# Start-up reordering of the first query and key projections, PE warm-up matmuls, and a Sqrt-based final token norm

A Trainium2 kernel in Tile, reviewed for correctness before it was run.

## The reference

~~~python
import jax, jax.numpy as jnp
from jax import lax
import numpy as np
D_MODEL = 1024
BATCH = 1
SEQ = 512
DEPTH = 2
RET_HEADS = 4
RET_DK = 128
RET_DV = 256
RET_QK = RET_HEADS * RET_DK
RET_V = RET_HEADS * RET_DV
RET_CHUNK = 128
ROPE_BASE = 10000.0
SB_HEADS = 8
SB_DH = 64
SB_W = SB_HEADS * SB_DH
SB_BLOCK = 128
FF = ((8 * D_MODEL + 3 * 256 - 1) // (3 * 256)) * 256
NORM_EPS = 1e-6
IN_SPLITS = (RET_QK, RET_QK, RET_V, RET_V, SB_W, SB_W, SB_W, D_MODEL, D_MODEL)
IN_COLS = sum(IN_SPLITS)
kernel_name = "hybrid_retention_stickbreaking_gated"
def _rmsnorm(x, g):
    x32 = x.astype(jnp.float32)
    y = x32 * lax.rsqrt(jnp.mean(x32 * x32, axis=-1, keepdims=True) + NORM_EPS)
    return (y * g.astype(jnp.float32)).astype(x.dtype)
def _split_cols(p):
    offs = np.cumsum(IN_SPLITS)[:-1].tolist()
    return jnp.split(p, offs, axis=-1)
def _rope(x):
    S, d = x.shape[1], x.shape[-1]
    half = d // 2
    pos = jnp.arange(S, dtype=jnp.float32)
    inv = 1.0 / (ROPE_BASE ** (jnp.arange(half, dtype=jnp.float32) / half))
    ang = pos[:, None] * inv[None, :]
    cos = jnp.cos(ang)[None, :, None, :]
    sin = jnp.sin(ang)[None, :, None, :]
    x32 = x.astype(jnp.float32)
    x1, x2 = x32[..., :half], x32[..., half:]
    return jnp.concatenate([x1 * cos - x2 * sin, x1 * sin + x2 * cos], axis=-1)
def _retention_chunkwise(q, k, v):
    B, S, H, DK = q.shape
    DV = v.shape[-1]
    C = RET_CHUNK
    N = S // C
    log_g = jnp.log1p(-jnp.exp2(-5.0 - jnp.arange(H, dtype=jnp.float32)))
    q = q.reshape(B, N, C, H, DK)
    k = k.reshape(B, N, C, H, DK)
    v = v.reshape(B, N, C, H, DV)
    i = jnp.arange(C, dtype=jnp.float32)
    diff = i[:, None] - i[None, :]
    dec = jnp.where(diff[None] >= 0,
                    jnp.exp(log_g[:, None, None] * jnp.maximum(diff, 0.0)[None]), 0.0)
    scores = jnp.einsum('bnihd,bnjhd->bnhij', q, k) * dec[None, None]
    o_intra = jnp.einsum('bnhij,bnjhe->bnihe', scores, v)
    k_dec = jnp.exp(log_g[:, None] * (C - 1.0 - i)[None, :])
    kv = jnp.einsum('bnjhd,hj,bnjhe->nbhde', k, k_dec, v)
    chunk_dec = jnp.exp(log_g * C)[None, :, None, None]
    def step(R, kv_n):
        return chunk_dec * R + kv_n, R
    _, R_prev = lax.scan(step, jnp.zeros((B, H, DK, DV), jnp.float32), kv)
    q_dec = jnp.exp(log_g[:, None] * (i + 1.0)[None, :])
    o_cross = jnp.einsum('bnihd,nbhde,hi->bnihe', q, R_prev, q_dec)
    return (o_intra + o_cross).reshape(B, S, H, DV)
def _head_norm(y):
    mu = jnp.mean(y, axis=-1, keepdims=True)
    var = jnp.mean(jnp.square(y - mu), axis=-1, keepdims=True)
    return (y - mu) * lax.rsqrt(var + NORM_EPS)
def _stick_breaking(q, k, v):
    B, S, H, d = q.shape
    scale = d ** -0.5
    outs = []
    for blk in range(S // SB_BLOCK):
        start, end = blk * SB_BLOCK, (blk + 1) * SB_BLOCK
        qb = q[:, start:end]
        kk = k[:, :end]
        vv = v[:, :end]
        z = jnp.einsum('bqhd,bkhd->bhqk', qb, kk).astype(jnp.float32) * scale
        q_pos = start + jnp.arange(SB_BLOCK)
        k_pos = jnp.arange(end)
        mask = (k_pos[None, :] < q_pos[:, None])[None, None]
        log_beta = jax.nn.log_sigmoid(z)
        log_one_minus = jnp.where(mask, jax.nn.log_sigmoid(-z), 0.0)
        suffix = lax.cumsum(log_one_minus, axis=3, reverse=True) - log_one_minus
        A = jnp.where(mask, jnp.exp(log_beta + suffix), 0.0)
        outs.append(jnp.einsum('bhqk,bkhd->bqhd', A.astype(v.dtype), vv))
    return jnp.concatenate(outs, axis=1)
def _mixer(h, w_in, w_ret_o, w_sb_o, w_out):
    B, S, _ = h.shape
    proj = jnp.einsum('bsd,df->bsf', h, w_in)
    rq, rk, rv, rg, sq, sk, sv, gr, gs = _split_cols(proj)
    rq = _rope(rq.reshape(B, S, RET_HEADS, RET_DK))
    rk = _rope(rk.reshape(B, S, RET_HEADS, RET_DK)) * (RET_DK ** -0.5)
    rv = rv.reshape(B, S, RET_HEADS, RET_DV).astype(jnp.float32)
    ret = _head_norm(_retention_chunkwise(rq, rk, rv)).reshape(B, S, RET_V).astype(h.dtype)
    ret = ret * jax.nn.silu(rg)
    ret = jnp.einsum('bsv,vd->bsd', ret, w_ret_o)
    sb = _stick_breaking(sq.reshape(B, S, SB_HEADS, SB_DH),
                         sk.reshape(B, S, SB_HEADS, SB_DH),
                         sv.reshape(B, S, SB_HEADS, SB_DH)).reshape(B, S, SB_W)
    sb = jnp.einsum('bsv,vd->bsd', sb, w_sb_o)
    merged = jax.nn.sigmoid(gr) * ret + jax.nn.sigmoid(gs) * sb
    return jnp.einsum('bsd,de->bse', merged, w_out)
def _swiglu(h, w_gate_up, w_down):
    gu = jnp.einsum('bsd,df->bsf', h, w_gate_up)
    g, u = gu[..., :FF], gu[..., FF:]
    return jnp.einsum('bsf,fd->bsd', jax.nn.silu(g) * u, w_down)
def setup_inputs(seed: int = 0) -> dict:
    key = jax.random.key(seed)
    ks = jax.random.split(key, 10)
    f32 = jnp.float32
    def w(k, shape, fan_in):
        return jax.random.normal(k, shape, f32) * (fan_in ** -0.5)
    return {
        "x": jax.random.normal(ks[0], (BATCH, SEQ, D_MODEL), f32),
        "norm_mix": 1.0 + 0.02 * jax.random.normal(ks[1], (DEPTH, D_MODEL), f32),
        "w_in": w(ks[2], (DEPTH, D_MODEL, IN_COLS), D_MODEL),
        "w_ret_o": w(ks[3], (DEPTH, RET_V, D_MODEL), RET_V),
        "w_sb_o": w(ks[4], (DEPTH, SB_W, D_MODEL), SB_W),
        "w_out": w(ks[5], (DEPTH, D_MODEL, D_MODEL), D_MODEL),
        "norm_ffn": 1.0 + 0.02 * jax.random.normal(ks[6], (DEPTH, D_MODEL), f32),
        "w_gate_up": w(ks[7], (DEPTH, D_MODEL, 2 * FF), D_MODEL),
        "w_down": w(ks[8], (DEPTH, FF, D_MODEL), FF),
        "norm_final": 1.0 + 0.02 * jax.random.normal(ks[9], (D_MODEL,), f32),
    }
def reference(x, norm_mix, w_in, w_ret_o, w_sb_o, w_out, norm_ffn, w_gate_up, w_down, norm_final):
    h = x
    for layer in range(DEPTH):
        hn = _rmsnorm(h, norm_mix[layer])
        h = h + _mixer(hn, w_in[layer], w_ret_o[layer], w_sb_o[layer], w_out[layer])
        hn = _rmsnorm(h, norm_ffn[layer])
        h = h + _swiglu(hn, w_gate_up[layer], w_down[layer])
    return _rmsnorm(h, norm_final)
_drawn_inputs = setup_inputs
def setup_inputs(seed=0):
    import zlib
    import numpy as np
    out = dict(_drawn_inputs(seed))
    spreads = {}
    factors = {'norm_ffn': 2.759, 'norm_final': 2.853}
    for name, (base, spread) in spreads.items():
        noise = np.random.default_rng([zlib.crc32(name.encode()), seed]).standard_normal(out[name].shape)
        drawn = base * np.exp(spread * noise) if base else spread * noise
        out[name] = __import__('jax').numpy.asarray(drawn.astype(out[name].dtype))
    for name, factor in factors.items():
        out[name] = (out[name] * factor).astype(out[name].dtype)
    return out
~~~

## The kernel before

This version passed the check below.

~~~python
from contextlib import ExitStack
import numpy as np
import concourse.bass as bass
import concourse.tile as tile
from concourse import mybir
from concourse._compat import with_exitstack
F32 = mybir.dt.float32
F32R = mybir.dt.float32r
I32 = mybir.dt.int32
BF16 = mybir.dt.bfloat16
AF = mybir.ActivationFunctionType
ALU = mybir.AluOpType
P = 128
D = 1024
T = 512
L = 2
KC = D // P
NT = T // P
RH, DK, DV = 4, 128, 256
SH, SD = 8, 64
FF = 2816
NF = FF // P
EPS = 1e-6
NEG = -1e30
ORDER = "S0 A0 B0 C0 S1 T0 U0+A1 V0+B1 C1 S2 T1 U1+A2 V1+B2 C2 S3 T2 U2+A3 V2+B3 C3 -0 T3 U3 V3"
DOWN = [(0, 8), (8, 15), (15, 22)]
class Trunk:
    def __init__(self, ctx, tc):
        self.tc, self.nc = tc, tc.nc
        pool = lambda name, bufs, **k: ctx.enter_context(tc.tile_pool(name=name, bufs=bufs, **k))
        self.const = pool("const", 1)
        self.wp = pool("wp", 3)
        self.low = pool("low", 33)
        self.rawp = pool("rawp", 3)
        self.res = pool("res", 1)
        self.sm = pool("sm", 2)
        self.slots = pool("slots", 39)
        self.psg = pool("psg", 4, space=bass.MemoryType.PSUM)
        self.psa = pool("psa", 4, space=bass.MemoryType.PSUM)
    def unit(self, src, n=1024):
        nc = self.nc
        raw = self.rawp.tile([P, 1024], F32, name="raw", tag="raw")
        with self.tc.issue_after(self.last_load):
            nc.sync.dma_start(out=raw[:, :n], in_=src)
        hi = self.wp.tile([P, 1024], F32R, name="whi", tag="whi")
        nc.scalar.activation(hi[:, :n], raw[:, :n], AF.Copy)
        lo = self.wp.tile([P, 1024], F32R, name="wlo", tag="wlo")
        nc.vector.tensor_tensor(out=lo[:, :n], in0=raw[:, :n], in1=hi[:, :n], op=ALU.subtract)
        return hi, lo
    def slot(self, name, dt=F32, low=False):
        return (self.low if low else self.slots).tile([P, T], dt, name=name, tag="low" if low else "slot")
    def bank(self):
        return self.psg.tile([P, T], F32, name="g", tag="g")
    def abank(self):
        return self.psa.tile([P, T], F32, name="a", tag="a")
    def mm3(self, out, ah, al, bh, bl, start, stop):
        mm = self.nc.tensor.matmul
        mm(out, lhsT=ah, rhs=bh, start=start, stop=False)
        mm(out, lhsT=ah, rhs=bl, start=False, stop=False)
        mm(out, lhsT=al, rhs=bh, start=False, stop=stop)
    def feature_tile(self, src, xs, ps=None, first=True, last=True, off=0):
        n = len(xs)
        hi, lo = self.unit(src, n * P) if not isinstance(src, tuple) else src
        if ps is None:
            ps = self.bank()
        for c, (xh, xl) in enumerate(xs):
            s = slice(off + c * P, off + (c + 1) * P)
            self.mm3(ps, hi[:, s], lo[:, s], xh, xl, first and c == 0, last and c == n - 1)
        return ps
    def token_tiles(self, srcs, xs, beside):
        ps = [self.bank() for _ in range(NT)]
        for u, src in enumerate(srcs):
            hi, lo = self.unit(src)
            for t in range(NT):
                for c in range(2):
                    xh, xl = xs[2 * u + c]
                    ts, s = slice(t * P, (t + 1) * P), slice(c * T, (c + 1) * T)
                    first, last = u == 0 and c == 0, u == KC // 2 - 1 and c == 1
                    self.mm3_swapped(ps[t], xh[:, ts], xl[:, ts], hi[:, s], lo[:, s], first, last)
            if u < len(srcs) - 1:
                beside()
        return ps
    def mm3_swapped(self, out, ah, al, bh, bl, start, stop):
        mm = self.nc.tensor.matmul
        mm(out, lhsT=ah, rhs=bh, start=start, stop=False)
        mm(out, lhsT=al, rhs=bh, start=False, stop=False)
        mm(out, lhsT=ah, rhs=bl, start=False, stop=stop)
    def rsqrt(self, v, new, on_act=False):
        nc = self.nc
        a, y = new("rs_a"), new("rs_y")
        yi = y.bitcast(I32)
        nc.vector.tensor_single_scalar(out=yi, in_=v.bitcast(I32), scalar=1, op=ALU.logical_shift_right)
        nc.vector.tensor_scalar(out=yi, in0=yi, scalar1=-1, scalar2=0x5F3759DF, op0=ALU.mult, op1=ALU.add)
        for _ in range(3):
            if on_act:
                nc.scalar.activation(a, y, AF.Square)
            else:
                nc.vector.tensor_tensor(out=a, in0=y, in1=y, op=ALU.mult)
            nc.vector.scalar_tensor_tensor(out=a, in0=a, scalar=-0.5, in1=v, op0=ALU.mult, op1=ALU.mult)
            nc.vector.scalar_tensor_tensor(out=y, in0=a, scalar=1.5, in1=y, op0=ALU.add, op1=ALU.mult)
        return y
    def rms_rows(self, acc, width, on_act=True):
        ps = self.abank()
        for i, part in enumerate(self.split(acc, "acc")):
            self.nc.tensor.matmul(ps, lhsT=self.onesr, rhs=part, start=i == 0, stop=i == 1)
        v = self.slot("rs_v")
        self.nc.vector.tensor_scalar(out=v, in0=ps, scalar1=1.0 / width, scalar2=EPS, op0=ALU.mult, op1=ALU.add)
        return self.rsqrt(v, self.slot, on_act)
    def rms_tokens(self, accs, width, ts=range(NT)):
        n = len(ts)
        ps = self.bank()
        for j, t in enumerate(ts):
            for i, acc in enumerate(accs):
                self.nc.tensor.matmul(ps[:, j : j + 1], lhsT=acc[:, t * P : (t + 1) * P], rhs=self.ones[:, 0:1], start=i == 0, stop=i == len(accs) - 1)
        v = self.sm.tile([P, NT], F32, name="rs_v", tag="rs_v")[:, :n]
        self.nc.vector.tensor_scalar(out=v, in0=ps[:, :n], scalar1=1.0 / width, scalar2=EPS, op0=ALU.mult, op1=ALU.add)
        return self.rsqrt(v, lambda name: self.sm.tile([P, NT], F32, name=name, tag=name)[:, :n])
    def start_norm(self, which):
        self.norm_col = which
        self.acc = None
        self.xs = []
    def feed(self, c, square=True):
        nc, x, g = self.nc, self.x[c], self.norms[:, self.norm_col * KC + c : self.norm_col * KC + c + 1]
        xh = self.slot("xh", F32R, True)
        nc.scalar.activation(xh, x, AF.Copy, scale=g)
        xl = self.slot("xl", F32R, True)
        nc.vector.scalar_tensor_tensor(out=xl, in0=x, scalar=g, in1=xh, op0=ALU.mult, op1=ALU.subtract)
        self.xs.append((xh, xl))
        if square:
            self.square(c)
    def load_start(self, xT, norms, wf):
        nc = self.nc
        self.first = {}
        self.tc.keep_in_program_order(nc.scalar.preload_act_table_set("natural_log_exp_and_others"))
        def load(t, src):
            self.last_load = self.tc.keep_in_program_order(nc.sync.dma_start(out=t, in_=src)).ins
        def half(i, k):
            raw, hi, lo = self.slot("raw"), self.slot("whi", F32R), self.slot("wlo", F32R)
            load(raw, wf[8 + i][:, k * T : (k + 1) * T])
            nc.scalar.activation(hi, raw, AF.Copy)
            nc.vector.tensor_tensor(out=lo, in0=raw, in1=hi, op=ALU.subtract)
            self.first[i, k] = hi, lo
        self.start_norm(0)
        nc.scalar.dma_start(out=self.norms, in_=norms)
        for c in range(KC):
            load(self.x[c], xT[c * P : (c + 1) * P, :])
            self.feed(c, square=False)
            if c % 4 == 0:
                half(0, c // 4)
                half(1, c // 4)
            elif c % 4 == 1:
                half(2, c // 4)
                half(3, c // 4)
        for c in range(KC):
            self.square(c)
    def first_tiles(self):
        ps = [self.bank() for _ in range(4)]
        for c, (xh, xl) in enumerate(self.xs):
            for i in range(4):
                hi, lo = self.first[i, c // 4]
                s = slice(c % 4 * P, (c % 4 + 1) * P)
                self.mm3(ps[i], hi[:, s], lo[:, s], xh, xl, c == 0, c == KC - 1)
            if c == 4:
                rb = self.rms_rows(self.acc, D, on_act=False)
        return ps, rb
    def square(self, c):
        nc, x = self.nc, self.x[c]
        if self.acc is None:
            self.acc = self.sm.tile([P, T], F32, name="acc", tag="acc", bufs=1)
            nc.scalar.activation(self.acc, x, AF.Square)
        else:
            sq = self.sm.tile([P, T], F32, name="sq", tag="sq", bufs=2)
            nc.scalar.activation(sq, x, AF.Square)
            nc.gpsimd.tensor_tensor(out=self.acc, in0=self.acc, in1=sq, op=ALU.add)
    def split(self, src, name, low=False):
        nc = self.nc
        h, l = self.slot(name + "_h", F32R, low), self.slot(name + "_l", F32R, low)
        nc.scalar.activation(h, src, AF.Copy)
        nc.vector.tensor_tensor(out=l, in0=src, in1=h, op=ALU.subtract)
        return h, l
    def mixer(self, wf, wt, wsb, wro, wout, tabs, dec):
        nc, xs, slot = self.nc, self.xs, self.slot
        if self.first:
            first, rb = self.first_tiles()
        else:
            first = [self.feature_tile(wf[8], xs)]
            rb = self.rms_rows(self.acc, D)
        def scaled(u, name):
            ps = self.feature_tile(wf[u], xs)
            t = slot(name)
            nc.vector.tensor_tensor(out=t, in0=ps, in1=rb, op=ALU.mult)
            return t
        s_q, s_k = [], []
        for i in range(4):
            ps = first[i] if i < len(first) else self.feature_tile(wf[8 + i], xs)
            t = slot("sq")
            if self.first:
                nc.scalar.activation(t, ps, AF.Copy)
                ps = t
            nc.vector.scalar_tensor_tensor(out=t, in0=ps, scalar=SD**-0.5, in1=rb, op0=ALU.mult, op1=ALU.mult)
            s_q.append(t)
        self.first = None
        for i in range(4):
            s_k.append(scaled(12 + i, "sk"))
        s_v = []
        cosr, sinr = slot("cosr"), slot("sinr")
        for i, t in enumerate((cosr, sinr)):
            nc.scalar.dma_start(out=t, in_=tabs[i])
            nc.vector.tensor_tensor(out=t, in0=t, in1=rb, op=ALU.mult)
        qk = {}
        def rope(which, pr):
            u = which * 4 + pr * 2
            a = self.feature_tile(wf[u], xs)
            beside()
            b = self.feature_tile(wf[u + 1], xs)
            t = [slot("rt") for _ in range(4)]
            for ti, (s, tab) in zip(t, ((a, cosr), (b, sinr), (a, sinr), (b, cosr))):
                nc.vector.tensor_tensor(out=ti, in0=s, in1=tab, op=ALU.mult)
            for j in range(2):
                dst, s = slot("qk"), slice(64 * j, 64 * j + 64)
                nc.vector.tensor_tensor(out=dst[0:64, :], in0=t[0][s, :], in1=t[1][s, :], op=ALU.subtract)
                nc.vector.tensor_tensor(out=dst[64:128, :], in0=t[2][s, :], in1=t[3][s, :], op=ALU.add)
                qk[which, 2 * pr + j] = dst
            beside()
        vc = {}
        def values(half):
            ps = self.token_tiles([wt[half * 4 + i] for i in range(4)], xs, beside)
            for t in range(NT):
                v, (h, l) = slot("v"), (slot("vc_h", F32R, True), slot("vc_l", F32R, True))
                vc[t, half] = h, l
                for j in range(2):
                    c = slice(j * DV, (j + 1) * DV)
                    s = self.sm.tile([P, 1], F32, name="vs", tag="vs")
                    nc.scalar.activation(v[:, c], ps[t][:, c], AF.Copy, scale=ytok[:, t : t + 1], accum_out=s)
                    m = self.sm.tile([P, 1], F32, name="vm", tag="vm")
                    nc.vector.tensor_single_scalar(out=m, in_=s, scalar=-1.0 / DV, op=ALU.mult)
                    nc.scalar.activation(h[:, c], v[:, c], AF.Identity, bias=m)
                    nc.vector.scalar_tensor_tensor(out=l[:, c], in0=v[:, c], scalar=m, in1=h[:, c], op0=ALU.add, op1=ALU.subtract)
        sbx = []
        if self.norm_col:
            self.tc.keep_in_program_order(nc.scalar.preload_act_table_set("natural_log_exp_and_others"))
        ops = {}
        def stacked(pr):
            q, k = s_q[pr], s_k[pr]
            ops[pr] = []
            for j in range(2):
                m, o = slice(64 * j, 64 * j + 64), slice(64 - 64 * j, 128 - 64 * j)
                qq, kk, kl = slot("qq", F32R), slot("kk", F32R), slot("kl", F32R)
                nc.scalar.activation(kk[m, :], k[m, :], AF.Copy)
                nc.scalar.activation(qq[m, :], q[m, :], AF.Copy)
                nc.vector.tensor_tensor(out=qq[o, :], in0=q[m, :], in1=qq[m, :], op=ALU.subtract)
                nc.scalar.activation(kk[o, :], k[m, :], AF.Copy)
                for r in (m, o):
                    nc.vector.tensor_tensor(out=kl[r, :], in0=k[m, :], in1=kk[m, :], op=ALU.subtract)
                ops[pr].append((qq, kk, kl))
        at, cx = {}, {}
        def stick_weights(pr, kind):
            for j in range(2):
                parts = {"A": [(3, 0)], "B": [(2, 0)], "C": [(1, 0), (0, 256)]}[kind]
                n = T if kind == "A" else T - P
                zb = self.abank()
                z = zb[:, :n]
                qq, kk, kl = ops[pr][j]
                for i, o in parts:
                    w, qs = (i + 1) * P, slice(i * P, (i + 1) * P)
                    u = max(w, 2 * P)
                    nc.tensor.matmul(zb[:, o : o + u], lhsT=qq[:, qs], rhs=kk[:, :u], start=True, stop=False, skip_group_check=True)
                    nc.tensor.matmul(zb[:, o : o + u], lhsT=qq[:, qs], rhs=kl[:, :u], start=False, stop=True, skip_group_check=True)
                    cx[pr, j, i] = (kind, j, o)
                w, s = slot("w")[:, :n], slot("z")[:, :n]
                nc.scalar.activation(w, z, AF.Abs)
                nc.scalar.activation(w, w, AF.Exp, scale=-1.0)
                nc.scalar.activation(w, w, AF.Ln, bias=1.0)
                nc.vector.scalar_tensor_tensor(out=w, in0=z, scalar=0.0, in1=w, op0=ALU.max, op1=ALU.add)
                for i, o in parts:
                    e = o + (i + 1) * P
                    keep = self.keep[:, T - (i + 1) * P :]
                    nc.vector.tensor_tensor_scan(out=s[:, o:e][:, ::-1], data0=keep[:, ::-1], data1=w[:, o:e][:, ::-1], initial=NEG, op0=ALU.mult, op1=ALU.subtract)
                nc.vector.tensor_tensor(out=s, in0=z, in1=s, op=ALU.add)
                self.last_exp = nc.scalar.activation(s, s, AF.Exp).ins
                at[pr, kind, j] = s
        place = {}
        def stick_turn(pr, second):
            groups = [("M", [(0, 2, 0), (1, 2, 256)]), ("L0", [(0, 1, 0), (0, 3, 384)]), ("L1", [(1, 1, 0), (1, 3, 384)]), ("K0", [(0, 0, 0)]), ("K1", [(1, 0, 0)])]
            for name, parts in groups[3:] if second else groups[:3]:
                ps, t = self.abank(), slot("at")
                for j, kb, o in parts:
                    for i in range(kb, NT):
                        kind, _, zo = cx[pr, j, i]
                        nc.tensor.transpose(out=ps[:, o + (i - kb) * P : o + (i - kb + 1) * P], in_=at[pr, kind, j][:, zo + kb * P : zo + (kb + 1) * P], identity=self.ident)
                    place[pr, j, kb] = t[:, o : o + (NT - kb) * P]
                if name[0] == "K":
                    nc.vector.tensor_copy(t, ps)
                else:
                    nc.scalar.activation(t, ps, AF.Copy)
        def stick_values(pr):
            o = self.abank()
            for kb in range(NT):
                for j in range(2):
                    h = 2 * pr + j
                    nc.tensor.matmul(o[64 * j : 64 * j + 64, kb * P :], lhsT=s_v[kb][:, h * SD : (h + 1) * SD], rhs=place[pr, j, kb], start=kb == 0, stop=kb == NT - 1)
            sbx.append(self.split(o, "sb"))
        ro, sqs = {}, []
        parts, ret = {}, {}
        def retention_split(h):
            parts[h] = [self.split(qk[i, h], "rqk") for i in range(2)]
        def retention_weights(h):
            q, k = qk[0, h], qk[1, h]
            (qh, ql), (kh, kl) = parts[h]
            at = ret[h] = []
            for j in range(NT):
                n, o = T - j * P, 0 if j < NT - 1 else P
                ps, ks = self.abank()[:, :n], slice(j * P, (j + 1) * P)
                if o:
                    nc.tensor.matmul(ps, lhsT=k[:, ks], rhs=q[:, j * P :], start=True, stop=True)
                else:
                    self.mm3(ps, kh[:, ks], kl[:, ks], qh[:, j * P :], ql[:, j * P :], True, True)
                a, ah, al = slot("sc"), slot("sc_h", F32R), slot("sc_l", F32R)
                nc.vector.tensor_tensor(out=a[:, o : o + n], in0=ps, in1=self.dec[h][:, :n], op=ALU.mult)
                if o:
                    nc.gpsimd.memset(a[:, :o], 0.0)
                ah, al, a = (t[:, : o + n] for t in (ah, al, a))
                nc.scalar.activation(ah, a, AF.Copy)
                nc.vector.tensor_tensor(out=al, in0=a, in1=ah, op=ALU.subtract)
                at.append((T - o - n, ah, al))
        def retention_values(h):
            sq2 = []
            for e in range(2):
                ps = self.abank()
                for j, (o, ah, al) in enumerate(ret[h]):
                    c = slice((h % 2) * DV + e * P, (h % 2) * DV + (e + 1) * P)
                    vh, vl = vc[j, h // 2]
                    self.mm3(ps[:, o:], vh[:, c], vl[:, c], ah, al, j == 0, j == NT - 1)
                o, s = slot("ro"), slot("rsq")
                nc.scalar.activation(o, ps, AF.Copy)
                nc.scalar.activation(s, ps, AF.Square)
                ro[2 * h + e] = o
                sq2.append(s)
            nc.gpsimd.tensor_tensor(out=sq2[0], in0=sq2[0], in1=sq2[1], op=ALU.add)
            sqs.append(sq2[0])
        def pieces():
            for steps in ORDER.split():
                for step in steps.split("+"):
                    kind, pr = step[0], int(step[1])
                    if kind == "S":
                        stacked(pr)
                    elif kind in "TU":
                        stick_turn(pr, kind == "U")
                    elif kind == "V":
                        stick_values(pr)
                    elif kind in "ABC":
                        stick_weights(pr, kind)
                yield
        ytok = self.sm.tile([P, NT], F32, name="ytok", tag="ytok")
        ps = self.abank()
        for t in range(NT):
            nc.tensor.transpose(out=ps[:, t * P : (t + 1) * P], in_=rb[:, t * P : (t + 1) * P], identity=self.ident)
        nc.vector.tensor_copy(ytok, ps[:, ::P])
        todo = pieces()
        beside = lambda: next(todo, None)
        ps = self.token_tiles([wt[8 + i] for i in range(4)], xs, beside)
        for t in range(NT):
            v = slot("sv")
            nc.scalar.activation(v, ps[t], AF.Copy, scale=ytok[:, t : t + 1])
            s_v.append(v)
        beside()
        for which in range(2):
            for pr in range(2):
                rope(which, pr)
        for half in range(2):
            values(half)
            beside()
        retention_split(0)
        self.dec = [slot("dec") for _ in range(RH)]
        for h in range(RH):
            nc.scalar.dma_start(out=self.dec[h], in_=dec[h])
        rg, rbh, retx = [], [], []
        def gate(j):
            s = slot("sig")
            with self.tc.issue_after(self.last_exp):
                nc.scalar.activation(s, rg[j], AF.Sigmoid)
            nc.vector.tensor_tensor(out=ro[j], in0=ro[j], in1=rg[j], op=ALU.mult)
            nc.vector.tensor_tensor(out=s, in0=s, in1=rbh[j // 2], op=ALU.mult)
            nc.vector.tensor_tensor(out=ro[j], in0=ro[j], in1=s, op=ALU.mult)
            retx.append(self.split(ro[j], "rt", True))
        for h in range(RH):
            rg.append(scaled(16 + 2 * h, "rg"))
            beside()
            retention_weights(h)
            if h:
                rbh.append(self.rms_rows(sqs[h - 1], DV))
            rg.append(scaled(17 + 2 * h, "rg"))
            beside()
            retention_values(h)
            if h < RH - 1:
                retention_split(h + 1)
        sbo = []
        def attention_out(i, us):
            t = scaled(32 + i, "gs")
            with self.tc.issue_after(self.last_exp):
                nc.scalar.activation(t, t, AF.Sigmoid)
            ps = self.feature_tile(us, sbx, off=(i % 2) * T)
            nc.vector.tensor_tensor(out=t, in0=ps, in1=t, op=ALU.mult)
            sbo.append(t)
        for i in range(8):
            if i % 2 == 0:
                us = self.unit(wsb[i // 2])
            attention_out(i, us)
            if i == 1:
                rbh.append(self.rms_rows(sqs[3], DV))
            gate(i)
        gr, mx = [], []
        for i in range(8):
            gr.append(scaled(24 + i, "gr"))
            nc.scalar.activation(gr[i], gr[i], AF.Sigmoid)
        for i in range(8):
            g = gr[i]
            ps = self.feature_tile(wro[i], retx)
            nc.vector.tensor_tensor(out=g, in0=ps, in1=g, op=ALU.mult)
            nc.vector.tensor_tensor(out=g, in0=g, in1=sbo[i], op=ALU.add)
            mx.append(self.split(g, "mx", True))
        for i in range(8):
            ps = self.feature_tile(wout[i], mx)
            nc.vector.tensor_tensor(out=self.x[i], in0=self.x[i], in1=ps, op=ALU.add)
            if i == 0:
                self.start_norm(self.norm_col + 1)
            self.feed(i)
    def ffn(self, wgu, wdn, last):
        nc, xs, slot = self.nc, self.xs, self.slot
        ax = []
        for f in range(NF):
            g = self.feature_tile(wgu[2 * f], xs)
            if f == 0:
                rb = self.rms_rows(self.acc, D)
            gs = slot("g")
            nc.vector.tensor_tensor(out=gs, in0=g, in1=rb, op=ALU.mult)
            nc.scalar.activation(gs, gs, AF.Silu)
            u = self.feature_tile(wgu[2 * f + 1], xs)
            us = slot("u")
            nc.vector.tensor_tensor(out=us, in0=u, in1=rb, op=ALU.mult)
            nc.vector.tensor_tensor(out=us, in0=us, in1=gs, op=ALU.mult)
            ax.append(self.split(us, "a", f < 8))
        for i in range(KC - 1 if last else KC):
            ps = self.bank()
            for a, b in DOWN:
                self.feature_tile(wdn[i][:, a * P : b * P], ax[a:b], ps, a == 0, b == NF)
            nc.vector.tensor_tensor(out=self.x[i], in0=self.x[i], in1=ps, op=ALU.add)
            if i == 0:
                self.start_norm(self.norm_col + 1)
            if last:
                self.square(i)
                self.final_turn(i)
            else:
                self.feed(i)
        return ax
    def final_turn(self, c, lo=0, hi=T):
        nc = self.nc
        if c == 0:
            self.xt = [[self.slot("xt") for _ in range(2)] for _ in range(NT)]
        if c % 4 == 0:
            self.turned = [self.abank() for _ in range(NT)]
        xg = self.slot("xg")
        nc.scalar.activation(xg[:, lo:hi], self.x[c][:, lo:hi], AF.Copy, scale=self.norms[:, 4 * KC + c : 4 * KC + c + 1])
        for t in range(lo // P, hi // P):
            ps = self.turned[t]
            nc.tensor.transpose(out=ps[:, c % 4 * P : (c % 4 + 1) * P], in_=xg[:, t * P : (t + 1) * P], identity=self.ident)
            if c == 3:
                nc.vector.tensor_copy(self.xt[t][0], ps)
    def finish(self, wdn, ax, out):
        nc, c = self.nc, KC - 1
        units = [self.unit(wdn[c][:, a * P : b * P], (b - a) * P) for a, b in DOWN]
        for lo in (0, T // 2):
            hi = lo + T // 2
            ps = self.bank()[:, : T // 2]
            for (a, b), u in zip(DOWN, units):
                self.feature_tile(u, [(h[:, lo:hi], l[:, lo:hi]) for h, l in ax[a:b]], ps, a == 0, b == NF)
            x = self.x[c][:, lo:hi]
            nc.vector.tensor_tensor(out=x, in0=x, in1=ps, op=ALU.add)
            sq = self.slot("sq7")
            nc.scalar.activation(sq[:, lo:hi], x, AF.Square)
            self.final_turn(c, lo, hi)
            ts = range(lo // P, hi // P)
            y = self.rms_tokens([self.acc, sq], D, ts)
            for j, t in enumerate(ts):
                xt, rows = self.xt[t], slice(t * P, (t + 1) * P)
                nc.vector.tensor_scalar(out=xt[0], in0=xt[0], scalar1=y[:, j : j + 1], scalar2=None, op0=ALU.mult)
                nc.scalar.activation(xt[1], self.turned[t], AF.Copy, scale=y[:, j : j + 1])
                nc.sync.dma_start(out=out[rows, 0:T], in_=xt[0])
                nc.scalar.dma_start(out=out[rows, T:D], in_=xt[1])
    def run(self, xT, norms, tabs, dec, sqr, wf, wt, wsb, wro, wout, wgu, wdn, out):
        nc = self.nc
        c = lambda shape, name, dt=F32: self.const.tile(shape, dt, name=name)
        self.norms = c([P, 5 * KC], "norms")
        self.x = [self.res.tile([P, T], F32, name=f"x{i}") for i in range(KC)]
        self.ident, self.ones = (c([P, P], n) for n in ("ident", "ones"))
        self.load_start(xT, norms, wf[0])
        for i, t in enumerate((self.ident, self.ones)):
            with self.tc.issue_after(self.last_load):
                nc.sync.dma_start(out=t, in_=sqr[i])
        self.onesr = c([P, P], "onesr", F32R)
        nc.vector.tensor_copy(self.onesr, self.ones)
        self.keep = c([P, T], "keep", BF16)
        nc.gpsimd.memset(self.keep, 1.0)
        nc.gpsimd.affine_select(out=self.keep, in_=self.keep, pattern=[[-1, T]], base=T - P - 1, channel_multiplier=1, compare_op=ALU.not_equal, fill=0.0)
        for l in range(L):
            self.mixer(wf[l], wt[l], wsb[l], wro[l], wout[l], tabs, dec)
            ax = self.ffn(wgu[l], wdn[l], l == L - 1)
        self.finish(wdn[L - 1], ax, out)
@with_exitstack
def trunk(ctx, tc, *args):
    Trunk(ctx, tc).run(*args)
def _constants():
    half = DK // 2
    inv = np.float32(1.0) / (10000.0 ** (np.arange(half) / half)).astype(np.float32)
    ang = (inv[:, None] * np.arange(T, dtype=np.float32)[None, :]).astype(np.float64)
    tabs = np.stack([np.tile(f(ang), (2, 1)) for f in (np.cos, np.sin)])
    log_g = np.log1p(-np.exp2(-5.0 - np.arange(RH)))
    diff = np.arange(T)[None, :] - np.arange(P)[:, None]
    dec = np.exp(log_g[:, None, None] * np.maximum(diff, 0)[None]) * (diff >= 0)[None] * DK**-0.5
    sqr = np.stack([np.eye(P), np.ones((P, P))])
    return {k: np.ascontiguousarray(v.astype(np.float32)) for k, v in dict(tabs=tabs, dec=dec, sqr=sqr).items()}
def _columns(w, cols):
    k = w.shape[1] // P
    t = w[:, :, cols].reshape(L, k, P, -1, P)
    return np.ascontiguousarray(t.transpose(0, 3, 2, 1, 4)).reshape(L, -1, P, k * P)
def _rows(w, lo, n):
    t = w[:, :, lo : lo + n].reshape(L, KC // 2, 2, P, n // T, T)
    return np.ascontiguousarray(t.transpose(0, 4, 1, 3, 2, 5)).reshape(L, -1, P, 2 * T)
def kernel(**inputs):
    import concourse.bacc as bacc
    from concourse.bass_utils import run_bass_kernel_spmd
    a = {k: np.asarray(v) for k, v in inputs.items()}
    w_in, wgu = a["w_in"], a["w_gate_up"]
    rope = []
    for base in (0, RH * DK):
        for pr in range(2):
            for half in range(2):
                for h in (2 * pr, 2 * pr + 1):
                    rope += list(range(base + h * DK + half * 64, base + h * DK + half * 64 + 64))
    r = lambda lo, n: list(range(lo, lo + n))
    feat = rope + r(3072, 512) + r(3584, 512) + r(2048, 1024) + r(4608, 1024) + r(5632, 1024)
    gu = [c for f in range(NF) for base in (0, FF) for c in r(base + f * P, P)]
    norms = np.stack([a["norm_mix"][0], a["norm_ffn"][0], a["norm_mix"][1], a["norm_ffn"][1], a["norm_final"]])
    arrays = {
        "xT": np.ascontiguousarray(a["x"][0].T),
        "norms": np.ascontiguousarray(norms.reshape(5, KC, P).transpose(2, 0, 1)).reshape(P, 5 * KC),
        **_constants(),
        "wf": _columns(w_in, feat),
        "wt": np.concatenate([_rows(w_in, 1024, 1024), _rows(w_in, 4096, 512)], 1),
        "wsb": np.ascontiguousarray(_columns(a["w_sb_o"], r(0, D)).reshape(L, 4, 2, P, T).transpose(0, 1, 3, 2, 4)).reshape(L, 4, P, 2 * T),
        "wro": _columns(a["w_ret_o"], r(0, D)),
        "wout": _columns(a["w_out"], r(0, D)),
        "wgu": _columns(wgu, gu),
        "wdn": _columns(a["w_down"], r(0, D)),
    }
    nc = bacc.Bacc("TRN2", target_bir_lowering=False, num_devices=1)
    args = [nc.dram_tensor(f"in_{k}", v.shape, F32, kind="ExternalInput").ap() for k, v in arrays.items()]
    args.append(nc.dram_tensor("out", (T, D), F32, kind="ExternalOutput").ap())
    with tile.TileContext(nc) as tc:
        trunk(tc, *args)
    res = run_bass_kernel_spmd(nc, [{f"in_{k}": v for k, v in arrays.items()}], core_ids=[0])
    return res.results[0]["out"][None]
~~~

## The change

The start of the kernel is rearranged so the tensor engine begins useful work sooner. Eight matmuls on a zero tile warm the array, and a new input `wq` holds the first-layer query weights by contraction chunk, so each 128-row chunk of weights is loaded, split and consumed next to its chunk of `xT`. The squares, the row norm and the scaling of the queries move behind the first matmuls, with key projections filling the gap. At the end, the per-token rsqrt becomes a ScalarE `Sqrt` with a preloaded table, a reciprocal and one Newton step.

~~~diff
--- before.py
+++ after.py
@@ -22,8 +22,9 @@
 NF = FF // P
 EPS = 1e-6
 NEG = -1e30
 ORDER = "S0 A0 B0 C0 S1 T0 U0+A1 V0+B1 C1 S2 T1 U1+A2 V1+B2 C2 S3 T2 U2+A3 V2+B3 C3 -0 T3 U3 V3"
+WARM = 8
 DOWN = [(0, 8), (8, 15), (15, 22)]
 class Trunk:
     def __init__(self, ctx, tc):
         self.tc, self.nc = tc, tc.nc
@@ -42,9 +43,9 @@
         raw = self.rawp.tile([P, 1024], F32, name="raw", tag="raw")
         with self.tc.issue_after(self.last_load):
             nc.sync.dma_start(out=raw[:, :n], in_=src)
         hi = self.wp.tile([P, 1024], F32R, name="whi", tag="whi")
-        nc.scalar.activation(hi[:, :n], raw[:, :n], AF.Copy)
+        self.last_hi = nc.scalar.activation(hi[:, :n], raw[:, :n], AF.Copy).ins
         lo = self.wp.tile([P, 1024], F32R, name="wlo", tag="wlo")
         nc.vector.tensor_tensor(out=lo[:, :n], in0=raw[:, :n], in1=hi[:, :n], op=ALU.subtract)
         return hi, lo
     def slot(self, name, dt=F32, low=False):
@@ -56,9 +57,9 @@
     def mm3(self, out, ah, al, bh, bl, start, stop):
         mm = self.nc.tensor.matmul
         mm(out, lhsT=ah, rhs=bh, start=start, stop=False)
         mm(out, lhsT=ah, rhs=bl, start=False, stop=False)
-        mm(out, lhsT=al, rhs=bh, start=False, stop=stop)
+        self.last_mm = mm(out, lhsT=al, rhs=bh, start=False, stop=stop).ins
     def feature_tile(self, src, xs, ps=None, first=True, last=True, off=0):
         n = len(xs)
         hi, lo = self.unit(src, n * P) if not isinstance(src, tuple) else src
         if ps is None:
@@ -111,67 +112,74 @@
         ps = self.bank()
         for j, t in enumerate(ts):
             for i, acc in enumerate(accs):
                 self.nc.tensor.matmul(ps[:, j : j + 1], lhsT=acc[:, t * P : (t + 1) * P], rhs=self.ones[:, 0:1], start=i == 0, stop=i == len(accs) - 1)
-        v = self.sm.tile([P, NT], F32, name="rs_v", tag="rs_v")[:, :n]
-        self.nc.vector.tensor_scalar(out=v, in0=ps[:, :n], scalar1=1.0 / width, scalar2=EPS, op0=ALU.mult, op1=ALU.add)
-        return self.rsqrt(v, lambda name: self.sm.tile([P, NT], F32, name=name, tag=name)[:, :n])
+        nc, new = self.nc, lambda name: self.sm.tile([P, NT], F32, name=name, tag=name)[:, :n]
+        v, r, a, y = new("rs_v"), new("rs_r"), new("rs_a"), new("rs_y")
+        nc.scalar.activation(r, ps[:, :n], AF.Sqrt, bias=self.eps, scale=1.0 / width)
+        nc.vector.tensor_scalar(out=v, in0=ps[:, :n], scalar1=1.0 / width, scalar2=EPS, op0=ALU.mult, op1=ALU.add)
+        nc.vector.reciprocal(y, r)
+        nc.vector.tensor_tensor(out=a, in0=y, in1=y, op=ALU.mult)
+        nc.vector.scalar_tensor_tensor(out=a, in0=a, scalar=-0.5, in1=v, op0=ALU.mult, op1=ALU.mult)
+        nc.vector.scalar_tensor_tensor(out=y, in0=a, scalar=1.5, in1=y, op0=ALU.add, op1=ALU.mult)
+        return y
     def start_norm(self, which):
         self.norm_col = which
         self.acc = None
         self.xs = []
-    def feed(self, c, square=True):
+    def feed(self, c, square=True, keep=lambda ins: ins):
         nc, x, g = self.nc, self.x[c], self.norms[:, self.norm_col * KC + c : self.norm_col * KC + c + 1]
         xh = self.slot("xh", F32R, True)
-        nc.scalar.activation(xh, x, AF.Copy, scale=g)
+        self.last_feed = keep(nc.scalar.activation(xh, x, AF.Copy, scale=g)).ins
         xl = self.slot("xl", F32R, True)
-        nc.vector.scalar_tensor_tensor(out=xl, in0=x, scalar=g, in1=xh, op0=ALU.mult, op1=ALU.subtract)
+        keep(nc.vector.scalar_tensor_tensor(out=xl, in0=x, scalar=g, in1=xh, op0=ALU.mult, op1=ALU.subtract))
         self.xs.append((xh, xl))
         if square:
             self.square(c)
-    def load_start(self, xT, norms, wf):
-        nc = self.nc
-        self.first = {}
-        self.tc.keep_in_program_order(nc.scalar.preload_act_table_set("natural_log_exp_and_others"))
+    def load_start(self, xT, norms, wq):
+        nc, keep = self.nc, self.tc.keep_in_program_order
+        keep(nc.scalar.preload_act_table_set("natural_log_exp_and_others"))
+        z, ps = self.sm.tile([P, T], BF16, name="zeros", tag="zeros", bufs=1), self.abank()
+        nc.vector.memset(z, 0.0)
+        for _ in range(WARM):
+            nc.tensor.matmul(ps, lhsT=z[:, :P], rhs=z, start=True, stop=True)
         def load(t, src):
-            self.last_load = self.tc.keep_in_program_order(nc.sync.dma_start(out=t, in_=src)).ins
-        def half(i, k):
-            raw, hi, lo = self.slot("raw"), self.slot("whi", F32R), self.slot("wlo", F32R)
-            load(raw, wf[8 + i][:, k * T : (k + 1) * T])
-            nc.scalar.activation(hi, raw, AF.Copy)
-            nc.vector.tensor_tensor(out=lo, in0=raw, in1=hi, op=ALU.subtract)
-            self.first[i, k] = hi, lo
+            self.last_load = keep(nc.sync.dma_start(out=t, in_=src)).ins
+        def part(c, lo, hi):
+            raw, (h, l), s = raws[c], self.first[c], slice(lo, hi)
+            load(raw[:, s], wq[c][:, s])
+            keep(nc.scalar.activation(h[:, s], raw[:, s], AF.Copy))
+            keep(nc.vector.tensor_tensor(out=l[:, s], in0=raw[:, s], in1=h[:, s], op=ALU.subtract))
+        self.first = [(self.slot("whi", F32R), self.slot("wlo", F32R)) for _ in range(KC)]
+        raws = [self.slot("raw") for _ in range(KC)]
         self.start_norm(0)
         nc.scalar.dma_start(out=self.norms, in_=norms)
+        part(0, 0, P)
         for c in range(KC):
             load(self.x[c], xT[c * P : (c + 1) * P, :])
-            self.feed(c, square=False)
-            if c % 4 == 0:
-                half(0, c // 4)
-                half(1, c // 4)
-            elif c % 4 == 1:
-                half(2, c // 4)
-                half(3, c // 4)
-        for c in range(KC):
-            self.square(c)
+            self.feed(c, square=False, keep=keep)
+            if c == 0:
+                part(0, P, T)
+            if c < KC - 1:
+                part(c + 1, 0, T)
+        with self.tc.issue_after(self.last_feed):
+            for c in range(KC):
+                self.square(c)
     def first_tiles(self):
         ps = [self.bank() for _ in range(4)]
-        for c, (xh, xl) in enumerate(self.xs):
+        for c, ((xh, xl), (hi, lo)) in enumerate(zip(self.xs, self.first)):
             for i in range(4):
-                hi, lo = self.first[i, c // 4]
-                s = slice(c % 4 * P, (c % 4 + 1) * P)
+                s = slice(i * P, (i + 1) * P)
                 self.mm3(ps[i], hi[:, s], lo[:, s], xh, xl, c == 0, c == KC - 1)
-            if c == 4:
-                rb = self.rms_rows(self.acc, D, on_act=False)
-        return ps, rb
+        return ps
     def square(self, c):
         nc, x = self.nc, self.x[c]
         if self.acc is None:
             self.acc = self.sm.tile([P, T], F32, name="acc", tag="acc", bufs=1)
             nc.scalar.activation(self.acc, x, AF.Square)
         else:
-            sq = self.sm.tile([P, T], F32, name="sq", tag="sq", bufs=2)
-            nc.scalar.activation(sq, x, AF.Square)
+            sq = self.sm.tile([P, T], F32, name="sq", tag="sq", bufs=2) if self.norm_col else self.slot("sq")
+            self.last_square = nc.scalar.activation(sq, x, AF.Square).ins
             nc.gpsimd.tensor_tensor(out=self.acc, in0=self.acc, in1=sq, op=ALU.add)
     def split(self, src, name, low=False):
         nc = self.nc
         h, l = self.slot(name + "_h", F32R, low), self.slot(name + "_l", F32R, low)
@@ -179,30 +187,43 @@
         nc.vector.tensor_tensor(out=l, in0=src, in1=h, op=ALU.subtract)
         return h, l
     def mixer(self, wf, wt, wsb, wro, wout, tabs, dec):
         nc, xs, slot = self.nc, self.xs, self.slot
+        keys = []
         if self.first:
-            first, rb = self.first_tiles()
+            first, banks = [], self.first_tiles()
+            units = [self.unit(wf[12 + i]) for i in range(2)]
+            with self.tc.issue_after(self.last_hi), self.tc.issue_after(self.last_square):
+                for ps in banks:
+                    first.append(slot("sq"))
+                    copy = nc.scalar.activation(first[-1], ps, AF.Copy).ins
+            keys = [self.feature_tile(units[0], xs)]
+            with self.tc.issue_after(copy), self.tc.issue_after(self.last_mm):
+                rb = self.rms_rows(self.acc, D, on_act=False)
+            keys.append(self.feature_tile(units[1], xs))
         else:
             first = [self.feature_tile(wf[8], xs)]
             rb = self.rms_rows(self.acc, D)
-        def scaled(u, name):
-            ps = self.feature_tile(wf[u], xs)
+        def scaled(u, name, ps=None):
+            ps = ps or self.feature_tile(wf[u], xs)
             t = slot(name)
-            nc.vector.tensor_tensor(out=t, in0=ps, in1=rb, op=ALU.mult)
+            self.last_scaled = nc.vector.tensor_tensor(out=t, in0=ps, in1=rb, op=ALU.mult).ins
             return t
         s_q, s_k = [], []
+        def queries():
+            for i in range(4):
+                ps = first[i] if i < len(first) else self.feature_tile(wf[8 + i], xs)
+                t = ps if self.first else slot("sq")
+                nc.vector.scalar_tensor_tensor(out=t, in0=ps, scalar=SD**-0.5, in1=rb, op0=ALU.mult, op1=ALU.mult)
+                s_q.append(t)
+        if not self.first:
+            queries()
         for i in range(4):
-            ps = first[i] if i < len(first) else self.feature_tile(wf[8 + i], xs)
-            t = slot("sq")
-            if self.first:
-                nc.scalar.activation(t, ps, AF.Copy)
-                ps = t
-            nc.vector.scalar_tensor_tensor(out=t, in0=ps, scalar=SD**-0.5, in1=rb, op0=ALU.mult, op1=ALU.mult)
-            s_q.append(t)
+            s_k.append(scaled(12 + i, "sk", keys[i] if i < len(keys) else None))
+        if self.first:
+            with self.tc.issue_after(self.last_scaled):
+                queries()
         self.first = None
-        for i in range(4):
-            s_k.append(scaled(12 + i, "sk"))
         s_v = []
         cosr, sinr = slot("cosr"), slot("sinr")
         for i, t in enumerate((cosr, sinr)):
             nc.scalar.dma_start(out=t, in_=tabs[i])
@@ -439,8 +460,10 @@
             us = slot("u")
             nc.vector.tensor_tensor(out=us, in0=u, in1=rb, op=ALU.mult)
             nc.vector.tensor_tensor(out=us, in0=us, in1=gs, op=ALU.mult)
             ax.append(self.split(us, "a", f < 8))
+        if last:
+            self.tc.keep_in_program_order(nc.scalar.preload_act_table_set("sqrt_and_others"))
         for i in range(KC - 1 if last else KC):
             ps = self.bank()
             for a, b in DOWN:
                 self.feature_tile(wdn[i][:, a * P : b * P], ax[a:b], ps, a == 0, b == NF)
@@ -486,20 +509,22 @@
                 nc.vector.tensor_scalar(out=xt[0], in0=xt[0], scalar1=y[:, j : j + 1], scalar2=None, op0=ALU.mult)
                 nc.scalar.activation(xt[1], self.turned[t], AF.Copy, scale=y[:, j : j + 1])
                 nc.sync.dma_start(out=out[rows, 0:T], in_=xt[0])
                 nc.scalar.dma_start(out=out[rows, T:D], in_=xt[1])
-    def run(self, xT, norms, tabs, dec, sqr, wf, wt, wsb, wro, wout, wgu, wdn, out):
+    def run(self, xT, norms, tabs, dec, sqr, wq, wf, wt, wsb, wro, wout, wgu, wdn, out):
         nc = self.nc
         c = lambda shape, name, dt=F32: self.const.tile(shape, dt, name=name)
         self.norms = c([P, 5 * KC], "norms")
         self.x = [self.res.tile([P, T], F32, name=f"x{i}") for i in range(KC)]
         self.ident, self.ones = (c([P, P], n) for n in ("ident", "ones"))
-        self.load_start(xT, norms, wf[0])
+        self.load_start(xT, norms, wq)
         for i, t in enumerate((self.ident, self.ones)):
             with self.tc.issue_after(self.last_load):
                 nc.sync.dma_start(out=t, in_=sqr[i])
         self.onesr = c([P, P], "onesr", F32R)
         nc.vector.tensor_copy(self.onesr, self.ones)
+        self.eps = c([P, 1], "eps")
+        nc.gpsimd.memset(self.eps, EPS)
         self.keep = c([P, T], "keep", BF16)
         nc.gpsimd.memset(self.keep, 1.0)
         nc.gpsimd.affine_select(out=self.keep, in_=self.keep, pattern=[[-1, T]], base=T - P - 1, channel_multiplier=1, compare_op=ALU.not_equal, fill=0.0)
         for l in range(L):
@@ -544,8 +569,9 @@
     arrays = {
         "xT": np.ascontiguousarray(a["x"][0].T),
         "norms": np.ascontiguousarray(norms.reshape(5, KC, P).transpose(2, 0, 1)).reshape(P, 5 * KC),
         **_constants(),
+        "wq": np.ascontiguousarray(w_in[0][:, 3072 : 3072 + T]).reshape(KC, P, T),
         "wf": _columns(w_in, feat),
         "wt": np.concatenate([_rows(w_in, 1024, 1024), _rows(w_in, 4096, 512)], 1),
         "wsb": np.ascontiguousarray(_columns(a["w_sb_o"], r(0, D)).reshape(L, 4, 2, P, T).transpose(0, 1, 3, 2, 4)).reshape(L, 4, P, 2 * T),
         "wro": _columns(a["w_ret_o"], r(0, D)),
~~~

## The check

The check is the build for the chip, then a run in the instruction-level simulator with its race detector on. The run must end, and the outputs must be finite and agree with the reference within bounds. The ways it can end:

A. it passes
B. a data race: two accesses to the same memory (SBUF, PSUM or DRAM) that nothing orders, a PSUM bank conflict among them
C. a semaphore race: a wait that different increments can meet, or an increment or clear that is not ordered with a wait and can change what the wait sees
D. deadlock or hang: instructions wait on each other for ever, whether the build finds the cycle, the simulator stops, or the run times out
E. NaN or inf turns up in an output or on the way
F. wrong values: finite, but they differ from the reference by more than the check allows
G. a read of memory that was never written or still holds another tile's data, or an access out of bounds
H. the build refuses the kernel: no space, an operand or instruction that the hardware rules do not allow, or a check of the builder such as low-precision accumulation
I. the chip stops the program with an error

## The review, before the run

**Final norm, PSUM read by two engines.** This place deserves the least trust. In `rms_tokens`, `nc.scalar.activation(r, ps[:, :n], AF.Sqrt, ...)` and `nc.vector.tensor_scalar(out=v, in0=ps[:, :n], ...)` read one bank. No data dependency joins them, since `v` does not need `r`. The Trainium skill's "PSUM — Partial Sum Buffer" counts a ScalarE read against a VectorE read of one bank and quadrant as a collision.

The old kernel had no such pair: `split(o, "sb")` and `stick_weights` order their two readers through `h` or `w`. Here safety rests on the framework ordering every same-bank pair of accesses within a tensor, reads included. It is documented to do so.

**SBUF space.** Bytes per partition:
- `slots` 39×2048 = 79872 and `low` 33×2048 = 67584.
- `wp` 24576, `rawp` 12288, `res` 16384.
- `acc` and `sq` 6144.
- Constants about 2.7 KiB, plus the small `sm` tiles.

The old total is about 210–211 KB, depending on padding. The change adds `zeros` (1024), two `rs_r` and `eps`, at most about 1.4 KB. The Trainium skill's "SBUF — State Buffer" leaves 224−16, about 208 KiB. It fits, but narrowly: roughly 0.4 to 1.9 KB remain.

**Slots.** First writes run `raw0, whi0, wlo0, … raw7, whi7, wlo7` (24), `sq` ×7 (31), `first` ×4 (35), then `acc_h, acc_l, rs_v, rs_y, rs_a` (40) against 39. The eight `raw` tiles are released after their subtracts, which wait for nothing later, so there is no cycle. Creating the `whi`/`wlo` tiles before the raws is harmless, because a slot is taken at first write. `low` holds 16 of 33.

**Banks.** The four `first_tiles` banks fill `psg`. The `keys` banks wait for the ACT copies. Those copies wait on `last_hi`, `last_square` and the first matmuls, none of which needs a key bank. The `rms_rows` matmuls follow `last_mm` of `keys[0]` and take a `psa` bank. `sk2` and `sk3` take the banks freed by the last two copies. No cycle.

**Issue order.** `square` follows `last_feed` on ACT. `acc_h` follows `copy`. `queries()` follows `last_scaled` on DVE. Every edge points to an instruction traced earlier. The `keep` chain on SP, ACT and DVE has the same order as the data: part 0a, x0, part 0b, part 1, x1, and so on.

**Warm-up.** `memset(z)` precedes the matmuls by a tracked dependency. Operands are bf16, the output is fp32, and each matmul has `start=True, stop=True`. The bank is never read.

**Layout.** `w_in[0][:, 3072:3584].reshape(KC, P, T)` puts contraction rows `c*128+p` on partitions. `hi[:, i*128:(i+1)*128]` then selects the columns that `wf[8+i]` held. The dictionary order puts `wq` after `sqr`, as the new `run` signature does. `part(0,0,P)` and `part(0,P,T)` together cover the tile.

**Query and key scaling.** In layer 0, `t = ps` makes the multiply in place on an SBUF tile, as before. In layer 1, `self.first` is None, so new `sq` slots are used and the old path stands. `keys[i]` belongs to unit `12+i`. `ps or self.feature_tile(...)` relies on a tile being truthy, which an ordinary object is.

**Small buffers.** Two calls of `rms_tokens` meet two buffers of each `rs_*` tag. `eps` is set by `gpsimd.memset` before its only use as a bias.

**Numerics.** `y = 1/sqrt(ps/D + eps)`, then `(1.5 - 0.5*y*y*v)*y` with the same `v`, is a correct Newton step and absorbs a loose Sqrt. The argument is positive. The table preload affects only which set is resident; Copy and Square are cheap functions, and the skill says such functions appear in every set.

Semaphores are all generated, and no manual wait is added.

Chances: A 80%, B 7%, C 1%, D 4%, E 1%, F 1%, G 1%, H 4%, I 1%.

Forecast: A.

## The result

The version passed the check. It also gave the right result on a Trainium2 chip.

## Which parts matter

Each of these was run through the same check:

- the change without its part at lines 122 to 173 (from `def feed(self, c, square=True):`) of the kernel before: was refused by the build ("IndexError: index 8 for dimension 0 is out of range [0, 8) for [8, 128, 512]. Note bass does not support negative indexing. /   line 535, in trunk: Trunk(ctx, tc).run(*args) /   line 518, in run: self.load_start(xT, norms, wq)")

## Why

The pass and the correct chip run settle the outcome. The only partial run settles one small point. The ordering arguments below come from reading the code and were not isolated by any run.

**The new weight layout and its caller.** With the old `feed`, `load_start`, `first_tiles` and `square` put back, the build stopped with "IndexError: index 8 for dimension 0 is out of range [0, 8) for [8, 128, 512]". The old `load_start` indexes `wf[8 + i]`, while `run` now calls `self.load_start(xT, norms, wq)`, and `wq` has only `KC` = 8 chunks. Loader, caller and array therefore change together.

The values agree because `wq[c]` holds contraction rows `c*128` to `c*128+127` of columns 3072 to 3583. `s = slice(i * P, (i + 1) * P)` then picks the columns that `wf[8+i]` held. For chunk 0, `part(0, 0, P)` and `part(0, P, T)` together cover all 512 columns. Leaving out the second would leave columns 128 to 511 of that chunk's `raw`, `whi` and `wlo` unwritten for three of the four query tiles (not run).

**PSUM banks.** `first_tiles` takes all four `psg` banks. In code order the holders come next: the ACT copies under `issue_after(self.last_hi), self.tc.issue_after(self.last_square)`. The waiter follows them: the matmuls of `keys[0]`, which need the bank that the first copy frees.

The copies wait for unit conversions, squares and the first matmuls, and none of these needs a new `psg` bank. Had the copies been made to follow the key matmuls, copy and key would have waited on each other (not run). The norm's matmuls follow `self.last_mm` and use `psa`.

**SBUF slots.** First writes run 24 (`raw`, `whi`, `wlo`), 7 `sq`, 4 query copies, then `acc_h`, `acc_l`, `rs_v`, `rs_y` and `rs_a`. That is 40 against 39. Each `raw` is finished after its own copy and subtract, which precede the norm, so a slot comes free without waiting on later work. Total SBUF fits by roughly 0.4 to 1.9 KB, depending on padding, and the build accepted it.

**One call of `queries()` per layer.** Layer 1 enters by `if not self.first`, and layer 0 by `if self.first` after the keys. `self.first = None` stands after both. Moved between the two tests, it would leave `s_q` empty in layer 0, and `stacked` would fail on its index (not run).

**The final norm.** The ACT `Sqrt` into `r` and the DVE `tensor_scalar` into `v` both read `ps`, and neither needs the other's result. The framework is documented to serialize same-bank pairs within a tensor, and the race detector reported nothing. No run isolates that rule.

Numerically, a relative error e in the estimate `y` becomes about 1.5e² after the Newton step, because `v` is computed apart from the Sqrt. Without that step the output would carry the Sqrt table's error directly; whether the check would allow that was not run.

**Warm-up.** The memset of `z` precedes the matmuls through a tracked dependency, and nothing reads their output tile. Without the memset they would read unwritten memory (not run).

## On a chip

The correct result on a Trainium2 chip closes the question of values for that run, but shows nothing about speed, so the gain from warm-up and reordering is open. The Trainium skill's "PSUM — Partial Sum Buffer" states that colliding reads can return wrong data, at the edge of the overlap even without an error, so the two reads of `ps` in `rms_tokens` must be held apart by an ordering and not by timing.

## The review in hindsight

The forecast was right. The deciding steps were the counts: 40 first writes against 39 slots with the `raw` tiles free by then, and the bank chain in which the copies wait on steps "none of which needs a key bank". The layout step, which matched `wq` chunks to the columns of `wf[8+i]`, also holds, and the refused partial run confirms that loader and caller form one unit.

The least trusted place was well chosen: `rms_tokens` gained two readers of one bank on different engines with no data link. The review closed it with "It is documented to do so", which rests on the framework's rule and not on a line of the kernel. The pass agrees with that, but no run isolates it.

## What to carry to other kernels

When a tensor's layout changes, check its loader, its caller and its indices as one unit: restoring the old loader and its helpers under the new caller here indexed chunk 8 of an array with 8 chunks. When a change adds a second engine that reads a PSUM tile, look for what orders the two readers, because two reads of one bank can collide too. When evacuating copies are delayed, confirm that none of the instructions they wait for needs the banks they free.
